# A change to a kernel

A Trainium2 kernel in raw Bass. Each change is traced through the code before it is run; then its result is given, and at the end why.

## The inputs

From the reference program:

~~~python
D_MODEL = 1024
BATCH = 1
SEQ = 256
DEPTH = 2
DEC_BATCH = 8
DEC_SEQ = 1
PAST_LEN = 1024
PAGE_SIZE = 128
N_A_LAYERS = DEPTH // 2
N_B_LAYERS = DEPTH - N_A_LAYERS
RET_HEADS = D_MODEL // 256
RET_DK = D_MODEL // RET_HEADS
RET_DV = 2 * RET_DK
RET_CHUNK = 128
ROPE_BASE = 10000.0
FOX_HEADS = D_MODEL // 64
FOX_HD = 64
Q_BLOCK = 128
N_GROUPS = 4
EXPERTS_PER_GROUP = 8
N_EXPERTS = N_GROUPS * EXPERTS_PER_GROUP
TOP_K_INNER = 2
D_EXPERT = D_MODEL // 4
EPS = 1e-6
NEG_INF = -1e30
kernel_name = 'yoco_retnet_fox_hmoe_step'
~~~

The reference program's inputs, by name, type and shape:

~~~text
x_prompt: float32 [1, 256, 1024]
x_sample: float32 [8, 1, 1024]
c_prompt: float32 [1, 1024]
c_sample: float32 [8, 1024]
state_ret: float32 [1, 8, 4, 256, 512]
cache_k: float32 [80, 128, 16, 64]
cache_v: float32 [80, 128, 16, 64]
cache_logf: float32 [80, 128, 16]
page_table: int32 [8, 8]
w_mod: float32 [2, 1024, 6144]
b_mod: float32 [2, 6144]
g_mix: float32 [2, 1024]
g_ffn: float32 [2, 1024]
w_ret_in: float32 [1, 1024, 6144]
w_ret_out: float32 [1, 2048, 1024]
g_kv: float32 [1024]
w_kvmod: float32 [1024, 2048]
b_kvmod: float32 [2048]
w_kv: float32 [1024, 2048]
w_f: float32 [1024, 16]
b_f: float32 [16]
w_fq: float32 [1, 1024, 1024]
w_fo: float32 [1, 1024, 1024]
w_rg: float32 [2, 1024, 4]
w_re: float32 [2, 1024, 32]
w_e_gate: float32 [2, 1024, 8192]
w_e_up: float32 [2, 1024, 8192]
w_e_down: float32 [2, 8192, 1024]
g_final: float32 [1024]
~~~

## The kernel

This version passes the check below. Parts that the changes do not touch are left out, as marked.

~~~python
from contextlib import ExitStack
import numpy as np
import concourse.bass as bass
from concourse import mybir
F32 = mybir.dt.float32
I32 = mybir.dt.int32
BF16 = mybir.dt.bfloat16
ALU = mybir.AluOpType
ACT = mybir.ActivationFunctionType
AX = mybir.AxisListType.X
ds = bass.ds
P = 128
D = 1024
KT = D // P
TP, NS = 256, 8
T = TP + NS
NC = 1 + NS
# ... lines 18 to 24 left out
NE = NG * EG
FF = D // 4
# ... lines 27 to 32 left out
PAIRS = NE // 2
ROWS = 64
WR = ROWS - NS
XW = 10
# ... lines 37 to 43 stand in the diff
S_KV = S_FQ + 8
S_FO = S_KV + 8
S_M1C = S_FO + 4
S_M1D = S_M1C + 8
# ... lines 48 to 59 stand in the diff
for _name in MOD_AT:
    MODS[_name] = (MOD_AT[_name], len(MOD_AT[_name]), _at)
    _at += len(MOD_AT[_name])
# ... lines 63 to 72 left out
for _name, _n in (("ident", P), ("ones", P), ("fold", P // MG), ("eps", 1),
# ... lines 74 to 83 left out
V_BMOD, V_BKV, V_GAIN, V_BF = 0, 96, 112, 160
# ... lines 85 to 88 left out
def plan_homes():
    homes, last, times, r = [], {}, [0] * RL, 0
    for lo, hi, size in SPANS:
        order = [(r + j) % R for j in range(R)] + list(range(R, size))
        for n in range(lo, hi):
            at = order[(n - lo) % size]
# ... lines 95 to 101 left out
class Turns:
    def __init__(self):
        self.count = [0] * 8
        self.at = {}
    def add(self, key, bank):
        self.at[key] = (bank, self.count[bank])
        self.count[bank] += 1
L = [0, 1, 2, 3]
X0, X1, X2, M = 4, 5, 6, 7
def plan_turns():
    t = Turns()
    def mods(g, lo=0, hi=None):
        for i in range(lo, MODS[g][1] if hi is None else hi):
            t.add(("row", g, i), (X1, X2)[(MODS[g][2] + i) % 2])
        if lo == 0:
# ... lines 117 to 126 stand in the diff
    def rows(p):
        if p % 4 == 0:
# ... lines 129 to 169 left out
    for i in range(8):
# ... lines 171 to 173 left out
        if i == 5:
            t.add("sam_norm", X2)
# ... lines 176 to 182 stand in the diff
            t.add(("rout", n, m), L[(2 * n + m) % 4])
    def moe(l):
        if l == 0:
            mods("m0d", 0, 5)
# ... lines 187 to 190 left out
        for c in range(TC):
            for i in range(2):
                t.add(("ht", l, c, i), L[2 * c + i])
        if l == 0:
            mods("m0d", 5, 9)
# ... lines 196 to 271 left out
class Steps:
    def __init__(self, eng, sem):
        self.eng, self.sem, self.n, self.offset = eng, sem, 0, None
    def step(self, ins):
        ins.then_inc(self.sem, 1)
        self.n += 1
    def wait(self):
        self.eng.wait_ge(self.sem, self.n if self.offset is None else self.offset + self.n)
    def enter(self, it, per):
        self.offset, self.per, self.start = it * per, per, self.n
# ... lines 282 to 285 left out
def build(nc, consts, x_in, c_in, vecs, wsmall, wstream, kcache, vcache, lfcache, ptable, state,
          y_out, sp_out, ss_out, k_out, vp_out, vs_out, lf_out):
    at = plan_turns()
    ctx = ExitStack()
    with ctx:
        def sb(name, shape, dt=F32):
            return ctx.enter_context(nc.sbuf_tensor(name, shape, dt))
        def sem(name):
            return ctx.enter_context(nc.semaphore(name))
# ... lines 295 to 301 left out
        xn = sb("xn", [P, KT, T])
        h = sb("h", [P, KT, T])
        ring = sb("ring", [P, R, SW])
        mod = [sb(f"mod{l}", [P, 48, NC]) for l in range(2)]
# ... lines 306 to 316 left out
        arena = sb("arena", [P, arena_cols])
# ... lines 318 to 320 left out
            def take(self, *shape, rows=P):
                n = int(np.prod(shape))
                a = arena[0:rows, self.at:self.at + n]
                self.at += n
                assert self.at <= arena_cols, self.at
                if len(shape) == 2:
                    a = a.rearrange("p (a b) -> p a b", a=shape[0])
                if len(shape) == 3:
                    a = a.rearrange("p (a b c) -> p a b c", a=shape[0], b=shape[1])
                return a
# ... lines 331 to 362 left out
        me = Region(0)
        act_g = me.take(FF)
        aff = me.take(FF)
        aff_T = me.take(2, P)
# ... lines 367 to 382 stand in the diff
        r4 = me.take(8, 3, NG)
        r8 = me.take(8, 3, EG)
        r1 = me.take(8, 3)
        le4 = me.take(3, EG, NG)
        chosen = me.take(3, 3 * NE).rearrange("p i (c e) -> p i c e", c=3)
        rf = me.take(4 * NE)
        rank = rf[:, 0:2 * NE].rearrange("p (c e) -> p c e", c=2)
        first, number = rf[:, 2 * NE:3 * NE], rf[:, 3 * NE:4 * NE]
        pos = me.take(TC, NE)
        over = me.take(TC, NE)
        where = me.take(2, TC * NE).rearrange("p i (c e) -> p i c e", c=TC)
        place_of = me.take(2, TC)
        key_of = me.take(2, TC)
        more = me.take(NE)
        upto_more = me.take(2, 16 + NE)
# ... lines 398 to 404 stand in the diff
        far_val = me.take(3, XW, rows=1)
        fx = Region(0)
# ... lines 407 to 410 left out
        fv = fx.take(2, D)
        qz_cols = fx.take(NS * 260)
        qz_of = qz_cols[:, 0:NS * KT * MW].rearrange("p (b t n) -> p b t n", b=NS, t=KT)
        p_past = qz_cols[:, 0:D]
        pT_past = qz_cols[:, D:2 * D].rearrange("p (g n) -> p g n", g=NPG)
        qa = fx.take(KT, MW)
        v_sam = fx.take(D, rows=NS)
# ... lines 418 to 449 left out
        bank = [ctx.enter_context(nc.psum_tensor(f"bank{i}", [P, 512], F32)) for i in range(8)]
# ... lines 451 to 475 left out
        pick_ready = sem("pick_ready")
# ... lines 477 to 482 stand in the diff
        silu_ready = sem("silu_ready")
        far_in = [sem(f"far_in{l}") for l in range(2)]
        far_product = [sem(f"far_product{l}") for l in range(2)]
        far_silu = [sem(f"far_silu{l}") for l in range(2)]
        far_moved = [sem(f"far_moved{l}") for l in range(2)]
# ... lines 488 to 497 left out
        far_squared = [sem(f"far_squared{l}") for l in range(2)]
# ... lines 499 to 523 left out
        def c_(name, rows=P):
            a, n = CONST[name]
            return cst[0:rows, a:a + n]
        ident, ones = c_("ident"), c_("ones")
# ... lines 528 to 543 left out
        def free(key):
            return drained[at[key][0]]
        def moved(eng, key):
            b, n = at[key]
            eng.wait_ge(drained[b], n + 1)
# ... lines 549 to 609 left out
        def _(pool):
# ... lines 611 to 634 left out
            def load_page(cache, r, page_id):
                pool.dma_start(page[:, r, :], cache[ds(page_id, 1)].rearrange("a p n -> p (a n)")) \
# ... lines 637 to 642 stand in the diff
                            whole = wstream[ds(pair_of[e] + (base + n), 1)].rearrange("a p n -> p (a n)")
                            if n < 4:
# ... lines 645 to 647 left out
                            else:
                                of = whole.rearrange("p (e c) -> p e c", e=2)[:, ds(side_of[e], 1), :] \
                                    .rearrange("p e c -> p (e c)")
                                to = far_w[j][:, e * D:(e + 1) * D]
                            pool.dma_start(to, of).then_inc(far_in[l], 16)
                    with pool.Fori(0, FAR) as i:
                        pair_of = [pool.value_load(far_ids[0:1, ds(i * 2 + e, 1)], min_val=0, max_val=6 * (PAIRS - 1))
# ... lines 655 to 657 left out
                        for third in range(3):
                            pool.wait_ge(far_product[l], i * 5 + third)
# ... lines 660 to 689 left out
        def _(pe):
            first_of_slot = [False]
            def mm(out, w, rhs, start, stop, done=None):
                ins = nc.tensor.matmul(out, w, rhs, start=start, stop=stop, skip_group_check=True)
                if first_of_slot[0]:
                    ins.then_inc(slot_used, 1)
                    first_of_slot[0] = False
                elif done is not None:
                    ins.then_inc(done, 1)
# ... lines 699 to 702 left out
            def begin(key):
                b, n = at[key]
                if n > 0:
                    pe.wait_ge(drained[b], n)
                return bank[b], filled[b]
            def rms(r):
                ps, full = begin(("rms", r))
                pe.wait_ge(squared, r + 1)
# ... lines 711 to 723 stand in the diff
                for k in range(KT):
                    if tiles is not None:
# ... lines 726 to 729 left out
            def mod_turn(g, i):
                moved(pe, ("row", g, i))
                if i == 0:
                    mod_ps[g] = begin(("mod", g))
                ps, full = mod_ps[g]
                for m in range(2):
                    ins = nc.tensor.matmul(ps[:, (2 * i + m) * NC:(2 * i + m + 1) * NC],
                                           mrow[:, (MODS[g][2] + i) % 2, m * P:(m + 1) * P],
                                           c_("fold")[:, 0:NC], start=True, stop=True)
                if i == MODS[g][1] - 1:
                    ins.then_inc(full, 1)
            def mods(g, lo=0, hi=None):
                slots, n, _ = MODS[g]
                for i in range(lo, n if hi is None else hi):
                    take_slot(slots[i])
                    w = slot(slots[i])
                    ps, full = begin(("row", g, i))
                    for k in range(KT):
                        rows = slice(k % MG * MW, k % MG * MW + MW)
                        mm(ps[rows, 0:256], cs[:, k, :], w[:, k, :], k < MG, k >= KT - MG,
                           full if k == KT - 1 else None)
                    if i:
                        mod_turn(g, i - 1)
                    if i == n - 1:
                        mod_turn(g, i)
            pe.wait_ge(consts_in, 32)
# ... lines 756 to 762 stand in the diff
                ps, full = begin(key)
                for k in range(KT):
                    rows = slice(k % MG * MW, k % MG * MW + MW)
                    mm(ps[rows, 0:256], src[:, k, :], w[:, k, :], k < MG, k >= KT - MG, full if k == KT - 1 else None)
            def values(key, n, src, i, c):
                w = slot(n)
                ps, full = begin((key, i, c))
                for k in range(KT):
                    mm(ps[:, 0:256], src[:, k, c * P:(c + 1) * P], w[:, k, :], k == 0, k == KT - 1,
                       full if k == KT - 1 else None)
            for i in range(8):
# ... lines 774 to 779 stand in the diff
                for u in (2 * p, 2 * p + 1):
                    hd, b = u // NS, u % NS
# ... lines 782 to 784 left out
            def read_states(p):
# ... lines 786 to 791 left out
                ps, full = bank[X1], filled[X1]
# ... lines 793 to 897 left out
            for i in range(8):
                n = G_AT[i]
# ... lines 900 to 903 left out
                if i == 5:
                    samples_norm()
# ... lines 906 to 912 stand in the diff
                for half in range(2):
                    j = S_RO + 2 * n + half
                    pe.wait_ge(o_ready, 4 + 4 * half)
                    take_slot(j)
                    w = slot(j)
                    for m in range(2):
                        if half == 0:
                            outs.append(begin(("rout", n, m)))
                        ps, full = outs[m]
                        for k in range(KT):
                            mm(ps[:, 0:T], w[:, k, m * P:(m + 1) * P], oret[:, half * KT + k, :],
                               half == 0 and k == 0, half == 1 and k == KT - 1,
                               full if half == 1 and k == KT - 1 else None)
                    if half == 0 and n:
                        rms_pair(1, n - 1, xn)
            def moe(l, base):
# ... lines 929 to 984 left out
                def spread_routes():
                    pe.wait_ge(gates_ready, l + 1)
                    for i, of in enumerate((key_of, r1[:, 2:4, 0:TC])):
                        ps, full = begin(("spread", l, i))
                        for j in range(2):
                            for c in range(TC):
# ... lines 991 to 995 left out
                    for e in range(2):
                        mm(ps[:, 0:PAIRS], c_("spread", NS)[:, e * P:(e + 1) * P], by_pair[:, e, :], e == 0, e == 1,
                           full if e else None)
                def gates_by_row():
                    pe.wait_ge(gate_cols_ready, l + 1)
                    for i in range(2):
                        ps, full = begin(("row_gate", l, i))
                        for k in range(4):
                            ins = nc.tensor.transpose(ps[:, k * P:(k + 1) * P],
                                                      gate_cols[:, 4 * i + k].rearrange("p e n -> p (e n)"), ident)
# ... lines 1006 to 1017 stand in the diff
                    pe.wait_ge(xw_ready, 2 * (PAIRS * l + p) + 2)
                    for j in range(4):
                        take_slot(n + j)
                        w = slot(n + j, 4)
                        for k in range(2):
                            for e in range(2):
                                rows = slice(ROWS * e, ROWS * e + ROWS)
# ... lines 1025 to 1038 left out
                    outs = [begin(("Y", l, p, i)) for i in range(2)]
                    for q in range(2):
# ... lines 1041 to 1044 left out
                        for i in range(2):
                            ps, full = outs[i]
                            for e in range(2):
                                rows = slice(ROWS * e, ROWS * e + ROWS)
                                mm(ps[rows, :], aff_T[:, q, rows], w[:, e, i * 512:(i + 1) * 512], q == 0, q == 1,
# ... lines 1050 to 1056 stand in the diff
                    with pe.Fori(0, FAR) as i:
                        pe.wait_ge(far_moved[l], i * 5 + 1)
                        for j in range(4):
# ... lines 1060 to 1062 left out
                            for k in range(2):
                                for e in range(2):
                                    rows = slice(ROWS * e, ROWS * e + ROWS)
                                    mm(bank[0][rows, :], xw[:, 0, 2 * j + k, rows], w[:, 2 * k + e, :], j + k == 0,
                                       j * k == 3, far_product[l] if j % 2 and k * e else None)
                        pe.wait_ge(far_moved[l], i * 5 + 2)
                        for q in range(2):
                            ins = nc.tensor.transpose(bank[1][:, q * P:(q + 1) * P], aff[:, q * P:(q + 1) * P], ident)
                        ins.then_inc(far_product[l], 1)
                        pe.wait_ge(far_moved[l], i * 5 + 3)
                        pe.wait_ge(far_in[l], i * 192 + 192)
                        for q in range(2):
                            w = far_w[q].rearrange("p (e c) -> p e c", e=2)
                            for n in range(2):
                                for e in range(2):
                                    rows = slice(ROWS * e, ROWS * e + ROWS)
                                    mm(bank[2 + n][rows, :], aff_T[:, q, rows], w[:, e, n * 512:(n + 1) * 512],
# ... lines 1080 to 1093 stand in the diff
                for m in range(2):
                    columns(("fq", i, m), S_FQ + 2 * i, m, h, KT if i + m == 0 else None)
# ... lines 1096 to 1100 left out
            def strip(s):
                return slice(MW * s, MW * s + MW)
            def key_pages(n):
                group, b = n // NS, n % NS
                cols = slice(group % 2 * 256, group % 2 * 256 + 256)
# ... lines 1106 to 1111 left out
                keys = page[:, r:r + 2, :].rearrange("p e (t n) -> p t e n", t=KT)
# ... lines 1113 to 1168 left out
            def head_scores(b):
                halves = [begin(("ps", hh, b)) for hh in range(2)]
                for c in range(2):
                    cols = slice(0, P) if c == 0 else slice(P, 3 * P)
                    keys = slice(0, (c + 1) * P)
# ... lines 1174 to 1239 left out
            for n in range(4):
                take_slot(FO_AT[n])
                for m in range(2):
                    columns(("fout", n, m), FO_AT[n], m, fo)
                    if n and m == 0:
                        rms_pair(3, n - 1, xn)
# ... lines 1246 to 1252 stand in the diff
                if scale is None:
                    return nc.scalar.activation(out, in_, ACT.Copy)
                return nc.scalar.activation(out, in_, ACT.Copy, scale=scale)
# ... lines 1256 to 1258 left out
            eps = c_("eps")
            def mods(g, lo=0, hi=None):
                for i in range(lo, MODS[g][1] if hi is None else hi):
                    ps = result(act, ("row", g, i))
                    copy(mrow[:, (MODS[g][2] + i) % 2, :], ps[:, 0:256]).then_inc(free(("row", g, i)), 1)
            def square_pair(r, i, sq):
                if r % 2 == 0 and i < 3:
                    moved(act, ("sum", r // 2 - 1, PAIRS - 1, 2 * i + 1))
                else:
                    act.wait_ge(x_pair, (0, 4, 5, 9)[r - 1] + (i if r % 2 else 0) + 1)
                pair = slice(2 * i, 2 * i + 2)
                nc.scalar.activation(sq[:, pair, :], x[:, pair, :], ACT.Square).then_inc(sq_pair, 1)
# ... lines 1271 to 1281 left out
            nc.scalar.activation(xn[:], x[:], ACT.Square).then_inc(squared, 1)
# ... lines 1283 to 1285 left out
            def scale_state(u):
                act.wait_ge(state_in[u % SB], 16 * (u // SB + 1))
                copy(st(u), st(u), GAMMA[u // NS]).then_inc(state_scaled, 1)
            def sample_rows(hd):
                ps = result(act, ("os", hd))
                copy(osb, ps[:]).then_inc(free(("os", hd)), 1)
            def head_square(hd):
# ... lines 1293 to 1295 left out
                nc.scalar.activation(squares, oret[:, 4 * hd:4 * hd + 4, 0:TP], ACT.Square).then_inc(o_squared, 1)
# ... lines 1297 to 1303 left out
            for i in range(8):
                for c in range(2):
                    ps = result(act, ("v", i, c))
                    copy(vtok[:, c, i * 256:(i + 1) * 256], ps[:, 0:256]).then_inc(free(("v", i, c)), 1)
# ... lines 1308 to 1312 left out
            for hd in range(RH):
                for v in range(4):
                    ps = result(act, ("ro", hd, v))
                    copy(oret[:, 4 * hd + v, 0:TP], ps[:, 0:TP]).then_inc(free(("ro", hd, v)), 1)
# ... lines 1317 to 1319 left out
                for s in range(2):
                    ps = result(act, ("rs", hd, s))
                    copy(sp_sb[:, s, :], ps[:]).then_inc(free(("rs", hd, s)), 1)
# ... lines 1323 to 1333 left out
            for i in range(8):
# ... lines 1335 to 1342 left out
                    sample_rows(3)
                if i == 5:
# ... lines 1345 to 1351 stand in the diff
                    for i in range(3):
                        square_pair(1, i, xn)
                    mods("m0d", 0, 2)
                else:
                    square_pair(3, 0, xn)
                    mods("m1c", 2, 4)
                    square_pair(3, 1, xn)
                    square_pair(3, 2, xn)
                    mods("m1c", 4, 6)
                square_pair(1 + 2 * l, 3, xn)
                rms_root(1 + 2 * l)
                if l == 0:
                    mods("m0d", 2, 5)
                else:
                    mods("m1c", 6)
                prompt_tiles(1 + 2 * l, coef, mod[l][:, 8 * SH2:8 * SH2 + 8, :])
                ps = result(act, ("logits", l))
                copy(lgT, ps[0:36, 0:T]).then_inc(free(("logits", l)), 1)
                for c in range(TC):
                    for i in range(2):
                        ps = result(act, ("ht", l, c, i))
                        copy(h_tok[:, c, i * 512:(i + 1) * 512], ps[:]).then_inc(free(("ht", l, c, i)), 1)
# ... lines 1374 to 1378 left out
                copy(count_T, ps[0:NE, 0:P]).then_inc(free(("count", l)), 1)
# ... lines 1380 to 1386 left out
                for k in range(KT):
                    ps = result(act, ("sorted", l, k))
                    copy(x_sorted[:, k, 0:PICKS], ps[:]).then_inc(free(("sorted", l, k)), 1)
                for p in range(PAIRS):
                    ps = result(act, ("GU", l, p))
                    nc.scalar.activation(act_g, ps[:, 0:FF], ACT.Silu).then_inc(silu_ready, 1)
                    if p == 0:
                        ps = result(act, ("spread", l, 1))
                        copy(gates, ps[:]).then_inc(free(("spread", l, 1)), 1)
                        for i in range(2):
                            ps = result(act, ("row_gate", l, i))
# ... lines 1398 to 1413 stand in the diff
            prompt_tiles(2, coef2, mod[1][:, 8 * SH1:8 * SH1 + 8, :])
            mods("kvm", 5)
            for i in range(4):
                for m in range(2):
                    ps = result(act, ("fq", i, m))
                    copy(fq[:, 2 * i + m, :], ps[:, 0:T], HD ** -0.5).then_inc(free(("fq", i, m)), 1)
# ... lines 1420 to 1424 left out
            for i in range(4):
                for m in range(2):
                    ps = result(act, ("fk", i, m))
                    copy(fk[:, 2 * i + m, :], ps[:, 0:T]).then_inc(free(("fk", i, m)), 1)
# ... lines 1429 to 1433 left out
            for i in range(4):
                for c in range(2):
                    ps = result(act, ("fv", i, c))
                    copy(fv[:, c, i * 256:(i + 1) * 256], ps[:, 0:256]).then_inc(free(("fv", i, c)), 1)
            act.wait_ge(shift_ready, 1)
            for i in range(2):
                ps = result(act, ("scores", i))
                nc.scalar.activation(p_past[:, i * 512:(i + 1) * 512], ps[:], ACT.Exp, bias=sneg,
                                     accum_out=sum3[:, i:i + 1]).then_inc(free(("scores", i)), 1)
# ... lines 1443 to 1450 left out
            def head_exp(b):
                for hh in range(2):
                    act.wait_ge(neg_max, 2 * b + hh + 1)
                    nc.scalar.activation(p_sb[:, hh, 0:P], s_sb[:, hh, 0:P], ACT.Exp, bias=hneg[:, hh, 0:1],
                                         accum_out=hsum[:, hh, 0:1])
                    nc.scalar.activation(p_sb[:, hh, P:3 * P], s_sb[:, hh, P:3 * P], ACT.Exp,
                                         bias=hneg[:, hh, 1:2], accum_out=hsum[:, hh, 1:2]).then_inc(p_raw, 1)
            ps = result(act, ("pastT", 0))
            copy(pT_past[:, 0:4, :], ps[:].rearrange("p (g n) -> p g n", g=4)).then_inc(free(("pastT", 0)), 1)
            for b in range(NS):
                head_exp(b)
                for hh in range(2):
                    ps = result(act, ("pT", hh, b))
                    copy(pT_sb[:, hh, :], ps[:, 0:3 * P]).then_inc(free(("pT", hh, b)), 1)
                ps = result(act, ("po", b))
# ... lines 1466 to 1472 stand in the diff
                copy(h[:, k, :], xn[:, k, :], gain[G_FINAL][:, k:k + 1]).then_inc(h_tile, 1)
            act.wait_ge(stored, 16 * 2)
# ... lines 1475 to 1477 left out
        def _(dve):
            own_steps = Steps(dve, dve_steps)
            step, wait = own_steps.step, own_steps.wait
            tt, stt, tsc = nc.vector.tensor_tensor, nc.vector.scalar_tensor_tensor, nc.vector.tensor_scalar
# ... lines 1482 to 1484 left out
            def add_bias(g, parts):
                ps = result(dve, ("mod", g))
                at_col = 0
                for out, v0 in parts:
                    tiles = out.shape[1]
                    ins = tt(out, ps[:, at_col:at_col + tiles * NC].rearrange("p (t c) -> p t c", c=NC),
                             bc(vec[:, v0:v0 + tiles].unsqueeze(2), [P, tiles, NC]), ALU.add)
                    at_col += tiles * NC
                ins.then_inc(free(("mod", g)), 1)
                moved(dve, ("mod", g))
# ... lines 1495 to 1502 left out
            def normalise_tiles(r, cf, sh):
# ... lines 1504 to 1511 left out
                for k in range(KT):
                    tt(xn[:, k, 0:TP], x[:, k, 0:TP], rstd[:, 0:TP], ALU.mult).then_inc(xn_tile, 1)
            def modulate(out, cf, g, table, shift, scale):
# ... lines 1515 to 1517 left out
                step(tt(out[:, :, TP:T], xn[:, :, TP:T], cf[:, :, 1:NC], ALU.mult))
                for k in range(KT):
                    tsc(out[:, k, 0:TP], xn[:, k, 0:TP], cf[:, k, 0:1], sh[:, k, 0:1], ALU.mult, ALU.add)
# ... lines 1521 to 1523 left out
            add_bias("m0a", [(mod[0][:, 0:16, :], V_BMOD)])
# ... lines 1525 to 1531 stand in the diff
                ps0 = result(dve, ("qk", i, 0))
                ps1 = result(dve, ("qk", i, 1))
# ... lines 1534 to 1538 left out
                step(tt(rot[:, 2, :], ps0[:, 0:T], sin, ALU.mult))
                step(tt(rot[:, 3, :], ps1[:, 0:T], cos, ALU.mult))
# ... lines 1541 to 1546 stand in the diff
                wait()
                step(tt(past_pre[:, :, g, :], past_pre[:, :, g - 1, :], past_lf[:, :, g - 1, :], ALU.add))
# ... lines 1549 to 1575 left out
            def rows_out(hd):
# ... lines 1577 to 1581 left out
                tt(rest, ps[:], out, ALU.subtract).then_inc(free(("vfold", hd)), 1)
# ... lines 1583 to 1698 left out
            def moe(l):
# ... lines 1700 to 1737 left out
                tt(r1[:, 6, :], r1[:, 4, :], r1[:, 2, :], ALU.subtract).then_inc(route_x, 1)
# ... lines 1739 to 1819 left out
                step(stt(r1[:, 1, :], r1[:, 7, :], 1.0, r1[:, 0, :], ALU.add, ALU.mult))
# ... lines 1821 to 1825 left out
                step(tsc(sample_w[:, 0, :], chosen[0:NS, 0, 2, :], r1[0:NS, 2, 2:3], None, ALU.mult))
                wait()
                stt(sample_w[:, 1, :], chosen[0:NS, 1, 2, :], r1[0:NS, 3, 2:3], sample_w[:, 0, :], ALU.mult, ALU.add) \
# ... lines 1829 to 1831 left out
                def take_windows(p):
                    for e in range(2):
                        start = start_of(slice(2 * p + e, 2 * p + e + 1))
# ... lines 1835 to 1844 stand in the diff
                        moved(dve, ("sum", l, p - 1, KT - 1))
                    for k in range(KT):
# ... lines 1847 to 1852 left out
                    take_windows(p)
                for e in range(2):
# ... lines 1855 to 1860 stand in the diff
                    tt(aff, ps[:, FF:2 * FF], act_g, ALU.mult).then_inc(free(("GU", l, p)), 1)
                    if p == 0:
                        ps = result(dve, ("spread", l, 0))
                        nc.vector.tensor_copy(keys, ps[:]).then_inc(free(("spread", l, 0)), 1)
                        ps = result(dve, ("sample_gates", l))
                        nc.vector.tensor_copy(sg[:, 0:PAIRS], ps[:, 0:PAIRS]).then_inc(free(("sample_gates", l)), 1)
# ... lines 1867 to 1869 left out
                    else:
                        add_rows(p - 1)
# ... lines 1872 to 1883 stand in the diff
                        moved(dve, ("sum", l, PAIRS - 1, k))
# ... lines 1885 to 1891 stand in the diff
                        match_rows(0, c_("rowkey")[:, ds(i + PAIRS, 1)], sg[:, ds(i + PAIRS, 1)], far_own, far_moved[l])
                        dve.wait_ge(far_product[l], i * 5 + 2)
                        dve.wait_ge(far_silu[l], i + 1)
                        tt(aff, bank[0][:, FF:2 * FF], act_g, ALU.mult).then_inc(far_moved[l], 1)
                        dve.wait_ge(far_product[l], i * 5 + 3)
# ... lines 1897 to 1906 stand in the diff
                        ins.then_inc(far_moved[l], 1)
                        far_own.leave(FAR)
                    dve.wait_ge(far_moved[l], 5 * FAR)
                wait()
                tsc(ms[:, 0, 0:1], ms[:, 0, 0:1], 0.0, None, ALU.mult).then_inc(x_pair, 1)
            moe(0)
            scaling(coef2, G_MIX1, mod[1], SC1)
            normalise_tiles(2, coef2, mod[1][:, 8 * SH1:8 * SH1 + 8, :])
            step(nc.vector.memset(n2s, 0.0))
            step(nc.vector.memset(lf_rep, 0.0))
            step(nc.vector.tensor_copy(only_bf, c_("negeye")))
            add_bias("kvm", [(kvmod[:], V_BKV)])
# ... lines 1919 to 1922 left out
            half = [slice(64 * r, 64 * r + 64) for r in range(2)]
# ... lines 1924 to 1941 left out
            tsc(fz[:, 0, :], ps[0:FH, 0:T], vec[0:FH, V_BF:V_BF + 1], None, ALU.add).then_inc(free("flogit"), 1)
            moved(dve, "flogit")
            stt(fz[:, 1, :], fz[:, 0, :], -1.0, fz[:, 0, :], ALU.mult, ALU.min).then_inc(f_neg, 1)
            dve.wait_ge(f_exp, 2)
            stt(fz[:, 1, :], fz[:, 0, :], 0.0, fz[:, 3, :], ALU.min, ALU.subtract).then_inc(logf_ready, 1)
# ... lines 1947 to 1963 left out
            tt(F_rest[:, 0, :], ps[:, 0:TP], F_piece[:, 0, :], ALU.subtract).then_inc(free("F"), 1)
# ... lines 1965 to 1987 left out
            tt(own8, ps[:, 0:NS], c_("of_sample"), ALU.mult).then_inc(free("own"), 1)
# ... lines 1989 to 1998 left out
            tsc(sneg, sneg, -1.0, None, ALU.mult).then_inc(shift_ready, 1)
# ... lines 2000 to 2002 left out
            def head_max(b, hh):
                ps = result(dve, ("ps", hh, b))
                tt(s_sb[:, hh, :], ps[:, 0:3 * P], c_("causal"), ALU.add).then_inc(free(("ps", hh, b)), 1)
# ... lines 2006 to 2009 left out
                tsc(hneg[:, hh, :], hmax[:, hh, :], -1.0, None, ALU.mult).then_inc(neg_max, 1)
            def norm_p(b, hh):
# ... lines 2012 to 2015 left out
                tsc(p_sb[:, hh, P:3 * P], p_sb[:, hh, P:3 * P], hinv[:, hh, 1:2], None, ALU.mult).then_inc(p_ready, 1)
# ... lines 2017 to 2068 left out
            for k in range(KT):
                tt(xn[:, k, :], x[:, k, :], rstd[:], ALU.mult).then_inc(xn_tile, 1)
# ... lines 2071 to 2111 left out
    for half in range(2):
# ... lines 2113 to 2162 left out
    ins = {
        "consts": constants(),
        "x_in": features(np.concatenate([a["x_prompt"][0], a["x_sample"][:, 0]])),
        "c_in": features(np.concatenate([a["c_prompt"], a["c_sample"]])),
        "vecs": vectors,
        "wsmall": np.concatenate(small, 1),
# ... lines 2169 to 2199 left out
~~~

## The check

Each version is built for the chip and then run in the instruction-level simulator with its race detector on. The run must end, and the outputs must be finite and agree with the reference within bounds. A version can fail by a data race, a semaphore race, a deadlock, NaN or inf, wrong values, a read of memory that it has not written, or a refusal by the build. The simulator fills memory that was never written with NaN and refuses most reads of bytes that still belong to an earlier tile.

## Change 1, to the kernel above

~~~diff
--- before.py
+++ after.py
@@ -37,7 +37,7 @@
 FAR = XW // 2
 TC = TP // P
 TROWS = [min(P, T - c * P) for c in range(3)]
-S_M0A, S_M0B, S_RET, S_M0C, S_RO, S_M0D, S_MOE0 = 0, 8, 12, 36, 44, 52, 64
+S_M0A, S_RET, S_RO, S_M0D, S_MOE0 = 0, 8, 44, 52, 64
 S_KVM = S_MOE0 + 3 * NE
 S_FQ = S_KVM + 8
 S_M1B = S_FQ + 1
@@ -48,12 +48,12 @@
 S_MOE1 = S_M1D + 4
 S_WIDE0 = S_RO
 SLOTS = S_MOE1 + 3 * NE
-QK_AT = [S_RET + i for i in range(8)]
-V_AT = [S_RET + 8 + i for i in range(8)]
-G_AT = [S_RET + 16 + i for i in range(8)]
+QK_AT = [S_RET + i for i in (0, 2, 4, 6, 8, 9, 10, 11)]
+V_AT = [S_RET + 12 + i for i in range(8)]
+G_AT = [S_RET + 20 + i for i in (0, 1, 2, 3, 4, 7, 10, 13)]
 FO_AT = [S_FO + i for i in (0, 3, 6, 7)]
-MOD_AT = {"m0a": [S_M0A + i for i in range(8)], "m0b": [S_M0B + i for i in range(4)],
-          "m0c": [S_M0C + i for i in range(8)], "m0d": [S_M0D + i for i in range(12)],
+MOD_AT = {"m0a": [S_M0A + i for i in range(8)], "m0b": [S_RET + i for i in (1, 3, 5, 7)],
+          "m0c": [S_RET + 20 + i for i in (5, 6, 8, 9, 11, 12, 14, 15)], "m0d": [S_M0D + i for i in range(12)],
           "kvm": [S_KVM + i for i in range(8)], "m1b": [S_M1B + 2 * i for i in range(4)],
           "m1c": [S_FO + i for i in (1, 2, 4, 5, 8, 9, 10, 11)], "m1d": [S_M1D + i for i in range(4)]}
 MODS, _at = {}, 0
@@ -117,10 +117,11 @@
             t.add(("mod", g), M)
     t.add(("rms", 0), X0)
     mods("m0a")
-    mods("m0b")
     for i in range(8):
         for m in range(2):
             t.add(("qk", i, m), L[(2 * i + m) % 4])
+        if i < 4:
+            mods("m0b", i, i + 1)
     def spread(p):
         for u in (2 * p, 2 * p + 1):
             t.add(("vb", u), (X0, M)[u % 2])
@@ -176,7 +177,8 @@
         t.add(("g", i, 1), L[(2 * i + 1) % 4])
         if i in AT_G:
             rows(AT_G[i])
-    mods("m0c")
+        if i >= 4:
+            mods("m0c", 2 * i - 8, 2 * i - 6)
     t.add(("rms", 1), X0)
     for n in range(4):
         for m in range(2):
@@ -367,16 +369,18 @@
         xw = me.take(2, KT, 2 * ROWS)
         x_sorted = me.take(KT, PICKS + WR)
         y_sb = me.take(D)
-        sq_at = me.at
         h_tok = me.take(TC, D)
         gate_cols = h_tok.rearrange("p c n -> p (c n)")[:, 0:D].rearrange("p (k e n) -> p k e n", k=KT, e=2)
-        me.take(KT * T - TC * D)
+        y_piece = h_tok.rearrange("p c n -> p (c n)")[:, 0:3 * D // 2].bitcast(BF16).rearrange("p (j n) -> p j n", j=3)
         pick = me.take(TC, PICKS)
         row_gate = pick.rearrange("p c n -> p (c n)")
         keys = me.take(2 * TP)
         gates = me.take(2 * TP)
         match = me.take(2 * TP)
-        G = me.take(2, T)
+        same = me.take(TP // 2).bitcast(BF16)
+        G = me.take(T).bitcast(BF16).rearrange("p (b n) -> p b n", b=2)
+        w_sum = me.take(1)
+        w_row = me.take(1)
         sg = me.take(PAIRS + FAR)
         lg = me.take(3, 36)
         lgT = me.take(T, rows=36)
@@ -398,7 +402,6 @@
         before_more = me.take(NE)
         far_base = me.take(NE)
         count_T = me.take(P, rows=NE)
-        sq_last = arena[:, sq_at:sq_at + KT * T].rearrange("p (k n) -> p k n", k=KT)
         sample_w = me.take(2, NE, rows=NS)
         far_of = me.take(2, XW, NE, rows=1)
         far_part = me.take(3, XW * NE, rows=1).rearrange("p r (j e) -> p r j e", j=XW)
@@ -477,6 +480,11 @@
         gates_ready = sem("gates_ready")
         gate_cols_ready = sem("gate_cols_ready")
         match_ready = sem("match_ready")
+        y_top = sem("y_top")
+        y_rest = sem("y_rest")
+        y_mid = sem("y_mid")
+        y_low = sem("y_low")
+        sq_read = sem("sq_read")
         far_known = sem("far_known")
         windows_ready = sem("windows_ready")
         xw_ready = sem("xw_ready")
@@ -637,6 +645,7 @@
                     .then_inc(page_in[r], 16)
             def far_weights(l):
                 with pool.If(further(pool, l) > 0):
+                    pool.wait_ge(sq_read, l + 1)
                     base = (S_MOE0, S_MOE1)[l]
                     def load(pair_of, side_of, j, n):
                         for e in range(2):
@@ -711,13 +720,13 @@
                 for k in range(KT):
                     mm(ps[:, 0:T], ones, xn[:, k, :], k == 0, k == KT - 1, full if k == KT - 1 else None)
             rms_ps = {}
-            def rms_pair(r, i, sq):
+            def rms_pair(r, i, sq, done=None):
                 if i == 0:
                     rms_ps[r] = begin(("rms", r))
                 ps, full = rms_ps[r]
                 pe.wait_ge(sq_pair, 4 * (r - 1) + i + 1)
                 for k in (2 * i, 2 * i + 1):
-                    mm(ps[:, 0:T], ones, sq[:, k, :], k == 0, k == KT - 1, full if k == KT - 1 else None)
+                    mm(ps[:, 0:T], ones, sq[:, k, :], k == 0, k == KT - 1, full if k == KT - 1 else done if k % 2 else None)
             def columns(key, n, m, src, tiles=None):
                 w = slot(n)
                 ps, full = begin(key)
@@ -756,7 +765,6 @@
             rms(0)
             pe.wait_ge(cond_ready, 1)
             mods("m0a")
-            mods("m0b")
             pe.wait_ge(h_ready, 1)
             def samples_in(key, n, src):
                 w = slot(n)
@@ -774,6 +782,8 @@
                 take_slot(QK_AT[i])
                 for m in range(2):
                     columns(("qk", i, m), QK_AT[i], m, h)
+                if i < 4:
+                    mods("m0b", i, i + 1)
             zeros = bc(ident[0:NS, NS:NS + 1], [NS, P])
             qz_rows = qz.rearrange("p s h n -> p (s h n)")
             def spread_rows(p):
@@ -906,7 +916,8 @@
                 columns(("g", i, 1), n, 1, h)
                 if i in AT_G:
                     read_states(AT_G[i])
-            mods("m0c")
+                if i >= 4:
+                    mods("m0c", 2 * i - 8, 2 * i - 6)
             pe.wait_ge(sam_ready, 1)
             for n in range(4):
                 outs = []
@@ -1006,12 +1017,14 @@
                         ins.then_inc(full, 1)
                 def add_rows(p, ks):
                     if ks[0] == 0:
-                        moved(pe, ("Y", l, p, 0))
-                        moved(pe, ("Y", l, p, 1))
                         pe.wait_ge(match_ready, PAIRS * l + p + 1)
                     for k in ks:
+                        if k % 4 == 0:
+                            pe.wait_ge(y_low, 2 * (PAIRS * l + p) + k // 4 + 1)
                         ps, full = begin(("sum", l, p, k))
-                        mm(ps[:, 0:T], y_sb[:, k * P:(k + 1) * P], G[:, p % 2, :], True, True, full)
+                        for j in range(3):
+                            mm(ps[:, 0:T], y_piece[:, j, k * P:(k + 1) * P], G[:, p % 2, :], j == 0, j == 2,
+                               full if j == 2 else None)
                 for p in range(PAIRS):
                     n = base + 6 * p
                     ps, full = begin(("GU", l, p))
@@ -1050,7 +1063,7 @@
                                    full if q * e else None)
                 add_rows(PAIRS - 1, range(KT))
                 for i in range(3):
-                    rms_pair(2 + 2 * l, i, sq_last)
+                    rms_pair(2 + 2 * l, i, xn, sq_read if i == 2 else None)
                 with pe.If(further(pe, l) > 0):
                     for k in range(4, KT):
                         moved(pe, ("sum", l, PAIRS - 1, k))
@@ -1080,14 +1093,15 @@
                                        q == 0, q == 1, far_product[l] if q * n * e else None)
                         pe.wait_ge(far_moved[l], i * 5 + 4)
                         for k in range(KT):
-                            mm(bank[k][:, 0:T], y_sb[:, k * P:(k + 1) * P], G[:, 0, :], True, True,
-                               far_product[l] if k == KT - 1 else None)
+                            for j in range(3):
+                                mm(bank[k][:, 0:T], y_piece[:, j, k * P:(k + 1) * P], G[:, 0, :], j == 0, j == 2,
+                                   far_product[l] if k == KT - 1 and j == 2 else None)
                     pe.wait_ge(far_squared[l], 1)
                     for k in range(6):
-                        mm(rms_ps[2 + 2 * l][0][:, 0:T], ones, sq_last[:, k, :], k == 0, False)
+                        mm(rms_ps[2 + 2 * l][0][:, 0:T], ones, xn[:, k, :], k == 0, False)
             moe(0, S_MOE0)
             mods("kvm", 0, 2)
-            rms_pair(2, 3, sq_last)
+            rms_pair(2, 3, xn)
             mods("kvm", 2)
             for i in range(4):
                 take_slot(S_FQ + 2 * i)
@@ -1246,7 +1260,7 @@
                 if n < 2:
                     mods("m1c", 2 * n, 2 * n + 2)
             moe(1, S_MOE1)
-            rms_pair(4, 3, sq_last)
+            rms_pair(4, 3, xn)
         @block.scalar
         def _(act):
             def copy(out, in_, scale=None):
@@ -1345,7 +1359,8 @@
                     root_s = norm_s[:, 0, :, :]
                     moved(act, "sam_norm")
                     nc.scalar.activation(root_s, root_s, ACT.Sqrt, bias=eps, scale=1.0 / RV).then_inc(sam_rooted, 1)
-            mods("m0c")
+                if i >= 4:
+                    mods("m0c", 2 * i - 8, 2 * i - 6)
             def moe(l):
                 if l == 0:
                     act.wait_ge(state_out[SB - 1], 16 * len(range(SB - 1, NS * RH, SB)))
@@ -1398,16 +1413,23 @@
                             copy(row_gate[:, i * 512:(i + 1) * 512], ps[:]).then_inc(free(("row_gate", l, i)), 1)
                     ps = result(act, ("aT", l, p))
                     copy(aff_T, ps[:, 0:2 * P].rearrange("p (m n) -> p m n", m=2)).then_inc(free(("aT", l, p)), 1)
+                    for j in range(2):
+                        for i in range(2):
+                            if j == 0:
+                                moved(act, ("Y", l, p, i))
+                            else:
+                                act.wait_ge(y_rest, 2 * (PAIRS * l + p) + i + 1)
+                            copy(y_piece[:, j, i * 512:(i + 1) * 512], y_sb[:, i * 512:(i + 1) * 512]).then_inc((y_top, y_mid)[j], 1)
                 for i in range(3):
-                    square_pair(2 + 2 * l, i, sq_last)
+                    square_pair(2 + 2 * l, i, xn)
                 with act.If(further(act, l) > 0):
                     with act.Fori(0, FAR) as i:
                         act.wait_ge(far_product[l], i * 5 + 2)
                         nc.scalar.activation(act_g, bank[0][:, 0:FF], ACT.Silu).then_inc(far_silu[l], 1)
                     act.wait_ge(far_moved[l], 5 * FAR)
-                    nc.scalar.activation(sq_last[:, 0:6, :], x[:, 0:6, :], ACT.Square).then_inc(far_squared[l], 1)
+                    nc.scalar.activation(xn[:, 0:6, :], x[:, 0:6, :], ACT.Square).then_inc(far_squared[l], 1)
             moe(0)
-            square_pair(2, 3, sq_last)
+            square_pair(2, 3, xn)
             mods("kvm", 0, 2)
             rms_root(2)
             mods("kvm", 2, 5)
@@ -1466,7 +1488,7 @@
                 copy(fo[:, b, 0:TP], ps[:, 0:TP]).then_inc(free(("po", b)), 1)
             mods("m1c", 0, 2)
             moe(1)
-            square_pair(4, 3, sq_last)
+            square_pair(4, 3, xn)
             rms_root(4)
             for k in range(KT):
                 act.wait_ge(xn_tile, 3 * KT + k + 1)
@@ -1525,7 +1547,6 @@
             modulate(h, coef, G_MIX0, mod[0], SH1, SC1)
             dve.wait_ge(h_ready, 1)
             nc.vector.tensor_copy(hs[:, :, 0:NS], h[:, :, TP:T]).then_inc(hs_ready, 1)
-            add_bias("m0b", [(mod[0][:, 16:24, :], V_BMOD + 16)])
             dve.wait_ge(rest_in, 32)
             for i in range(8):
                 cos, sin = (c_("cosq"), c_("sinq")) if i < 4 else (c_("cosk"), c_("sink"))
@@ -1541,6 +1562,8 @@
                 wait()
                 tt(qk[:, 2 * i, :], rot[:, 0, :], rot[:, 1, :], ALU.subtract).then_inc(free(("qk", i, 0)), 1)
                 tt(qk[:, 2 * i + 1, :], rot[:, 2, :], rot[:, 3, :], ALU.add).then_inc(free(("qk", i, 1)), 1)
+                if i == 4:
+                    add_bias("m0b", [(mod[0][:, 16:24, :], V_BMOD + 16)])
             step(nc.vector.memset(past_pre[:, :, 0, :], 0.0))
             dve.wait_ge(lf_in, 16 * NPAGES)
             for g in range(1, NPG):
@@ -1835,10 +1858,11 @@
                         nc.vector.tensor_copy(xw[:, p % 2, :, ROWS * e:ROWS * e + WR], x_sorted[:, :, ds(start, WR)]) \
                             .then_inc(xw_ready, 1)
                 def match_rows(buf, key, sample, steps, done):
-                    steps.step(stt(match, keys, key, gates, ALU.is_equal, ALU.mult))
-                    steps.step(tsc(G[:, buf, TP:T], c_("mask"), sample, None, ALU.mult))
+                    steps.step(tsc(same, keys[:, TP:2 * TP], key, None, ALU.is_equal))
+                    steps.step(stt(match, keys, key, gates, ALU.is_equal, ALU.mult, accum_out=w_sum))
                     steps.wait()
-                    tt(G[:, buf, 0:TP], match[:, 0:TP], match[:, TP:2 * TP], ALU.add).then_inc(done, 1)
+                    steps.step(tt(w_row, w_sum, sample, ALU.add))
+                    stt(G[:, buf, 0:TP], keys[:, 0:TP], key, same, ALU.is_equal, ALU.add).then_inc(done, 1)
                 gate = mod[l][:, 8 * GT2:8 * GT2 + 8, :]
                 def add_rows(p):
                     if p:
@@ -1855,6 +1879,8 @@
                     nc.vector.tensor_copy(gate_cols[:, :, e, 0:WR], bc(gate[:, :, 0:1], [P, KT, WR]))
                     ins = nc.vector.tensor_copy(gate_cols[:, :, e, WR:ROWS], gate[:, :, 1:NC])
                 ins.then_inc(gate_cols_ready, 1)
+                for b in range(2):
+                    nc.vector.tensor_copy(G[:, b, TP:T], c_("mask"))
                 for p in range(PAIRS):
                     ps = result(dve, ("GU", l, p))
                     dve.wait_ge(silu_ready, PAIRS * l + p + 1)
@@ -1872,12 +1898,21 @@
                     if p + 2 < PAIRS:
                         take_windows(p + 2)
                     match_rows(p % 2, c_("rowkey")[:, p:p + 1], sg[:, p:p + 1], own_steps, match_ready)
-                    for i in range(2):
+                    wait()
+                    halves = [slice(i * 512, (i + 1) * 512) for i in range(2)]
+                    for i, half in enumerate(halves):
                         if p == 0:
                             moved(dve, ("row_gate", l, i))
                         ps = result(dve, ("Y", l, p, i))
-                        half = slice(i * 512, (i + 1) * 512)
-                        tt(y_sb[:, half], ps[:], row_gate[:, half], ALU.mult).then_inc(free(("Y", l, p, i)), 1)
+                        stt(y_sb[:, half], ps[:], w_row, row_gate[:, half], ALU.mult, ALU.mult) \
+                            .then_inc(free(("Y", l, p, i)), 1)
+                    for i, half in enumerate(halves):
+                        dve.wait_ge(y_top, 2 * (PAIRS * l + p) + i + 1)
+                        ins = tt(y_sb[:, half], y_sb[:, half], y_piece[:, 0, half], ALU.subtract)
+                        ins.then_inc(y_rest, 1)
+                    for i, half in enumerate(halves):
+                        dve.wait_ge(y_mid, 2 * (PAIRS * l + p) + i + 1)
+                        tt(y_piece[:, 2, half], y_sb[:, half], y_piece[:, 1, half], ALU.subtract).then_inc(y_low, 1)
                 add_rows(PAIRS - 1)
                 with dve.If(further(dve, l) > 0):
                     for k in range(4, KT):
@@ -1885,7 +1920,7 @@
                     dve.wait_ge(sq_pair, 4 * (1 + 2 * l) + 3)
                     far_own = Steps(dve, far_steps[l])
                     with dve.Fori(0, FAR) as i:
-                        far_own.enter(i, 2)
+                        far_own.enter(i, 8)
                         for e in range(2):
                             start = start_of(ds(i * 2 + (NE + e), 1))
                             nc.vector.tensor_copy(xw[:, 0, :, ROWS * e:ROWS * e + WR], x_sorted[:, :, ds(start, WR)])
@@ -1897,10 +1932,18 @@
                         nc.vector.tensor_copy(aff_T, bank[1][:, 0:2 * P].rearrange("p (m n) -> p m n", m=2)) \
                             .then_inc(far_moved[l], 1)
                         dve.wait_ge(far_product[l], i * 5 + 4)
+                        far_own.wait()
                         for n in range(2):
                             half = slice(n * 512, (n + 1) * 512)
-                            ins = tt(y_sb[:, half], bank[2 + n][:], row_gate[:, half], ALU.mult)
-                        ins.then_inc(far_moved[l], 1)
+                            far_own.step(stt(y_sb[:, half], bank[2 + n][:], w_row, row_gate[:, half], ALU.mult, ALU.mult))
+                        far_own.wait()
+                        far_own.step(nc.vector.tensor_copy(y_piece[:, 0], y_sb))
+                        far_own.wait()
+                        far_own.step(tt(y_sb, y_sb, y_piece[:, 0], ALU.subtract))
+                        far_own.wait()
+                        far_own.step(nc.vector.tensor_copy(y_piece[:, 1], y_sb))
+                        far_own.wait()
+                        tt(y_piece[:, 2], y_sb, y_piece[:, 1], ALU.subtract).then_inc(far_moved[l], 1)
                         dve.wait_ge(far_product[l], i * 5 + 5)
                         for k in range(KT):
                             ins = tt(x[:, k, :], x[:, k, :], bank[k][:, 0:T], ALU.add)
~~~

### Trace

1. Hunks in order.
 - Slot map: `S_M0B` and `S_M0C` vanish; `QK_AT`, `V_AT`, `G_AT` and `MOD_AT` are renumbered.
 - `plan_turns`: m0b row turns move between the qk turns, m0c row turns into g turns i>=4 (banks X1, X2, M).
 - Arena: `sq_last` and its pad are removed; `y_piece` (bf16, over `h_tok`), `same`, bf16 `G`, `w_sum` and `w_row` are added.
 - Semaphores: `y_top`, `y_rest`, `y_mid`, `y_low`, `sq_read`.
 - Pool: far weights wait on `sq_read`.
 - PE: `rms_pair` gains `done`; mods are interleaved; `add_rows` uses three bf16 matmuls; squares are read from `xn`.
 - ACT: m0c is interleaved; two copies per half go into `y_piece`; squares go to `xn`.
 - DVE: the m0b bias moves after qk i=4; `match_rows` is rewritten; y is scaled by `w_row` and split; the far loop has 8 steps.

2. Slots. `S_RET` = 8. PE takes qk0 at 8, m0b row 0 at 9, then 10, 11, 12, 13, 14, 15, and qk4..7 at 16..19. V is 20..27. G starts at 28: i=0..4 takes 28..32, then m0c rows 0 and 1 at 33, 34; i=5 takes 35, then 36, 37; i=6 takes 38, then 39, 40; i=7 takes 41, then 42, 43. The next is `S_RO` = 44. Every slot is taken once and in ascending order. The m0c index 2i-8..2i-6 runs 0..8, which is its length.

3. m0b turns. Can PE and DVE wait on each other? qk uses banks 0..3, m0b rows X1/X2, its mod turn M. `begin(("mod", g))` needs m0a drained from M, which DVE does before `h_ready`. PE finishes m0b at i=3 with `ins.then_inc(full, 1)`; DVE asks for it only after draining qk 4, and qk 4 reaches PE after m0b. ACT's m0b copies are in left-out lines; the hunk does not move them, and the printed DVE path to `h_ready` runs after m0a. `mrow` has two buffers: row i's copy needs row i's matmuls, which PE issues after `mod_turn(i-2)`. The Trainium skill states that matmuls start and complete in program order. This closes for the printed lines.

4. m0c turns. M is opened at i=4 and closed at i=7. A turn on M planned at i=5..7 would wait for a drain by DVE, which needs the fill that PE itself produces only at i=7. The vb turns use `(X0, M)`, driven by `AT_G`, which is left out. `samples_norm` runs at i=5 and needs every head's sample rows, and ACT's `sample_rows(3)` stands before the i==5 block. So state reads end by about i=4, and at i=4 `read_states` precedes the mods. `sam_norm` is on X2, planned at i=5 after rows 0, 1 and before rows 2, 3; PE issues it in that order, and ACT waits for it before its mods of i=5. No printed line gives a cycle; the exact `AT_G` entries stay unseen.

5. Arena. Growth is 128+2 columns; savings are 64 (pad) and 264 (`G`). The region shrinks by 198 columns, so no space sum is needed. `take(T).bitcast(BF16)` gives 528 = 2×264. `y_piece` takes 1536 fp32 columns = 3×1024 bf16, inside the 2048 of `h_tok`. `same` is 256 bf16 wide.

6. `y_piece` over `gate_cols`. Is a gate column overwritten before PE transposes it? ACT's first write at p=0 follows its own `result(act, ("row_gate", l, i))` for both i, so the transposes are complete. The `h_tok` columns past 1024 fed the sorting, whose results ACT drained before the pair loop.

7. Handshake for pair p. ACT copies piece 0 after `moved(act, ("Y", l, p, i))`; `y_top` reaches 2p+1, 2p+2. DVE subtracts after that and raises `y_rest`; ACT copies piece 1 and raises `y_mid`; DVE writes piece 2 and raises `y_low`. PE waits `y_low` 2p+1 at k=0 and 2p+2 at k=4; columns k=0..3 are the first 512. For l=1, p=0 the base is 32, which is what l=0 left (16 pairs, two each). Pieces 0 and 1 reach PE through DVE's waits on `y_top` and `y_mid`, so dropping the `moved(pe, ("Y", ...))` waits loses no order.

8. Overwrites. Piece 0 of p replaces what PE reads for p-1. DVE runs `add_rows(p - 1)`, draining all eight sums, before its Y of p, and ACT waits on that Y. ACT last read `y_sb` of p-1 before `y_mid`, which DVE awaited; DVE's own last read of it raised `y_low`, which PE's sums of p-1 awaited. `G[p % 2]` was last read by sums p-2, already drained.

9. Cycle? ACT at p waits for Y(p), which needs aT(p), copied earlier on ACT. PE's sums of p-1 need ACT's pieces p-1, which come before Silu(p). DVE at p needs Silu(p), then sums p-1. All arrows point to earlier items; closed.

10. DVE same-engine reads. The Trainium skill warns that the Vector engine's drain does not protect a read after write. `same` and `w_sum` are steps followed by `steps.wait()`; `w_row` is a step followed by `wait()` before the Y `stt`. The `y_sb` subtraction follows `y_top`, which descends from Y's own increment; the piece 2 subtraction follows `y_mid`, which descends from `y_rest`. The mask copies into `G` precede `match_ready`, which a later DVE instruction raises.

11. Values. A row's key matches at most one (token, choice) entry, so `w_sum` is that gate and `G` is 0 or 1, exact in bf16. Sample rows get `sg` and the mask. This needs `sg` zero on routed rows, as the spread of NS samples into their places implies. Three bf16 pieces hold about 24 bits of y, and products with 0/1 add up in fp32 PSUM. `accum_out` on the `stt` must sum; `w_sum` is fp32. No printed line shows that form of the call elsewhere, so it remains an open point.

12. Operands. The Y `stt` takes one PSUM tensor, a [P,1] pointer and one SBUF tensor, within the skill's limit of one PSUM tensor input. Both matmul operands are bf16 and their output is fp32.

13. `xn` as squares. ACT writes pair i after sum 2i+1 of the last pair is drained, long after the layer's own uses of `xn`. DVE rewrites `xn` only after the rms result, which follows PE's reads. In the far branch the pool waits `sq_read` >= l+1. PE raises it at k=5 of i=2 (`done if k % 2`), with no fresh slot flag pending, since the pair loop's matmuls consumed it. ACT rewrites `xn` after `far_moved` reaches 5·FAR.

14. Far loop steps: same, match, w_row (3), Y halves (2), piece 0, rest, piece 1 (3): 8, matching `enter(i, 8)`. `far_moved` is still raised five times: match, aff, aff_T, piece 2, x. `far_product` still rises once per sum group, at k=7, j=2.

15. Weighing. No fault follows from the printed lines. The riskiest new access is ACT's write of `y_piece` over data PE may still read; it is closed by DVE's `add_rows(p - 1)` before Y(p) and ACT's `moved(act, ("Y", l, p, i))`. What remains is bank M held over g turns 5..7, and the `accum_out` form. The forecast is a pass.

Verdict before the run: it passes the check (chance of passing: 75 in 100).

### Result

The version passed the check. It also gave the right result on a Trainium2 chip.

## Why change 1 passed

A near version deadlocked:

~~~text
DeadlockException: Deadlock detected!
simulate(): machine quiescent with 23 timeline(s) still parked — deadlock:
  core 0 I-10368: parked on SemWait { wait: SyncWait { sync_type: semaphore, id: 102, ant_name: Some("filled2"), wait_mode: sem_ge_imm, wait_value: Some(22), wait_reg: None }, receive_overhead_ns: 7 }
  core 0 I-13364: parked on SemWait { wait: SyncWait { sync_type: semaphore, id: 127, ant_name: Some("slot_used"), wait_mode: sem_ge_reg, wait_value: None, wait_reg: Some("SP_tmp_185") }, receive_overhead_ns: 0 }
[cut]
~~~

From that version to this one:

~~~diff
--- before.py
+++ after.py
@@ -481,5 +481,4 @@
         gate_cols_ready = sem("gate_cols_ready")
         match_ready = sem("match_ready")
-        y_ready = sem("y_ready")
         y_top = sem("y_top")
         y_rest = sem("y_rest")
@@ -1415,8 +1414,11 @@
                     ps = result(act, ("aT", l, p))
                     copy(aff_T, ps[:, 0:2 * P].rearrange("p (m n) -> p m n", m=2)).then_inc(free(("aT", l, p)), 1)
-                    for j, (given, taken) in enumerate(((y_ready, y_top), (y_rest, y_mid))):
+                    for j in range(2):
                         for i in range(2):
-                            act.wait_ge(given, 2 * (PAIRS * l + p) + i + 1)
-                            copy(y_piece[:, j, i * 512:(i + 1) * 512], y_sb[:, i * 512:(i + 1) * 512]).then_inc(taken, 1)
+                            if j == 0:
+                                moved(act, ("Y", l, p, i))
+                            else:
+                                act.wait_ge(y_rest, 2 * (PAIRS * l + p) + i + 1)
+                            copy(y_piece[:, j, i * 512:(i + 1) * 512], y_sb[:, i * 512:(i + 1) * 512]).then_inc((y_top, y_mid)[j], 1)
                 for i in range(3):
                     square_pair(2 + 2 * l, i, xn)
@@ -1903,5 +1905,6 @@
                             moved(dve, ("row_gate", l, i))
                         ps = result(dve, ("Y", l, p, i))
-                        stt(y_sb[:, half], ps[:], w_row, row_gate[:, half], ALU.mult, ALU.mult).then_inc(y_ready, 1)
+                        stt(y_sb[:, half], ps[:], w_row, row_gate[:, half], ALU.mult, ALU.mult) \
+                            .then_inc(free(("Y", l, p, i)), 1)
                     for i, half in enumerate(halves):
                         dve.wait_ge(y_top, 2 * (PAIRS * l + p) + i + 1)
~~~

The easiest place to break was the Y bank. This change needs a new signal from DVE to ACT, because ACT now copies `y_sb` into `y_piece`, yet in this kernel the same DVE instruction also returns the PSUM bank. The passing version does both with one increment: `stt(y_sb[:, half], ps[:], w_row, ...)` ends in `.then_inc(free(("Y", l, p, i)), 1)`, and ACT waits with `moved(act, ("Y", l, p, i))`.

The rule comes from the code: `begin` waits `pe.wait_ge(drained[b], n)`, where `n` is the bank's count of planned earlier turns, so every turn must be drained exactly once. The near version's `stt` raised only `y_ready`. The Y turns were then never counted as drained, and PE's next turn on such a bank could not start.

The message fits. One timeline is parked on `filled2` at 22, likely a reader of a bank 2 turn that PE never filled. Another is parked on `slot_used`, likely the weight loads waiting for a stopped PE. The list is cut, and the bank assignment of Y is not printed, so the blocking pair is not named. The near version on a chip: not run.

The `y_top`, `y_rest`, `y_mid`, `y_low` chain orders the later pieces.

The trace in hindsight. The forecast was right. Steps 7, 8 and 9 decided it: the handshake, the reuse of `y_piece` and the acyclic order all hold against the code. None of them is false.

The trace relied on Y's drain (step 10, "Y's own increment") without counting that the rewritten `stt` still returns the bank through `free(("Y", l, p, i))`, the point where the near version failed.

Step 3 left the m0b copies on ACT open, and step 4 the entries of `AT_G`; both rested on left-out lines. Step 6's claim on sorting and step 11's single match and zero `sg` on routed rows were also unseen. The pass, with the chip's right result, settles bank M over g turns 5 to 7 and the summing `accum_out`.

To carry over. When a change rewrites the instruction that drains a PSUM bank and adds a new consumer of its result, check that this instruction, or a later one of the same engine, still raises the counter the next turn on that bank waits for, once per planned turn.
